# A change to a kernel

A Trainium2 kernel in Tile for eight cores. Each change is traced through the code before it is run; then its result is given, and at the end why.

## The inputs

From the reference program:

~~~python
D_MODEL = 1024
BATCH = 1
SEQ = 1024
DEPTH = 1
HEAD_DIM = 64
ATTN_HEADS = 8
ATTN_KV_HEADS = 2
ATTN_GROUP = ATTN_HEADS // ATTN_KV_HEADS
WINDOW = 128
ATTN_WIDTH = ATTN_HEADS * HEAD_DIM
ATTN_KV_WIDTH = ATTN_KV_HEADS * HEAD_DIM
RET_HEADS = 4
RET_HEAD_DIM = 128
RET_WIDTH = RET_HEADS * RET_HEAD_DIM
RET_CHUNK = 128
PEER_HEADS = 8
PEER_N_KEYS = 128
PEER_N_EXPERTS = PEER_N_KEYS * PEER_N_KEYS
PEER_QUERY_DIM = 256
PEER_HALF_DIM = PEER_QUERY_DIM // 2
PEER_TOPK = 16
PEER_BLOCK = 128
DEEPNORM_ALPHA = (2 * DEPTH) ** 0.25
DEEPNORM_BETA = (8 * DEPTH) ** -0.25
LN_EPS = 1e-5
GN_EPS = 1e-5
IN_SPLITS = (ATTN_WIDTH, ATTN_KV_WIDTH, ATTN_KV_WIDTH, RET_WIDTH, RET_WIDTH, RET_WIDTH, RET_WIDTH, D_MODEL, D_MODEL)
IN_WIDTH = sum(IN_SPLITS)
V_COLUMN_GROUPS = (2, 5)
kernel_name = "hybrid_swa_retention_peer_deepnorm"
_drawn_inputs = setup_float32
def setup_float32(seed: int = 0) -> dict:
    key = jax.random.key(0)
    ks = jax.random.split(key, 16)
    f32 = jnp.float32
    def normal(k, shape, scale):
        return jax.random.normal(k, shape, f32) * scale
    col_scale = np.concatenate([np.full((w,), DEEPNORM_BETA if i in V_COLUMN_GROUPS else 1.0, np.float32)
                                for i, w in enumerate(IN_SPLITS)])
    return {
        "x": normal(ks[0], (BATCH, SEQ, D_MODEL), 1.0),
        "w_in": normal(ks[1], (DEPTH, D_MODEL, IN_WIDTH), D_MODEL ** -0.5) * jnp.asarray(col_scale),
        "attn_sinks": normal(ks[2], (DEPTH, ATTN_HEADS), 0.5),
        "ret_gn_gain": 1.0 + normal(ks[3], (DEPTH, RET_WIDTH), 0.02),
        "w_attn_branch": normal(ks[4], (DEPTH, ATTN_WIDTH, D_MODEL), DEEPNORM_BETA * ATTN_WIDTH ** -0.5),
        "w_ret_branch": normal(ks[5], (DEPTH, RET_WIDTH, D_MODEL), DEEPNORM_BETA * RET_WIDTH ** -0.5),
        "w_out": normal(ks[6], (DEPTH, D_MODEL, D_MODEL), DEEPNORM_BETA * D_MODEL ** -0.5),
        "ln_mix_gain": 1.0 + normal(ks[7], (DEPTH, D_MODEL), 0.02),
        "ln_mix_bias": normal(ks[8], (DEPTH, D_MODEL), 0.02),
        "w_peer_query": normal(ks[9], (DEPTH, D_MODEL, PEER_HEADS * PEER_QUERY_DIM), D_MODEL ** -0.5),
        "peer_sub_keys": normal(ks[10], (DEPTH, 2, PEER_N_KEYS, PEER_HALF_DIM), PEER_HALF_DIM ** -0.5),
        "peer_down": normal(ks[11], (DEPTH, PEER_N_EXPERTS, D_MODEL), D_MODEL ** -0.5),
        "peer_up": normal(ks[12], (DEPTH, PEER_N_EXPERTS, D_MODEL), DEEPNORM_BETA),
        "ln_ffn_gain": 1.0 + normal(ks[13], (DEPTH, D_MODEL), 0.02),
        "ln_ffn_bias": normal(ks[14], (DEPTH, D_MODEL), 0.02),
    }
def setup_float32(seed=0):
    import zlib
    import numpy as np
    out = dict(_drawn_inputs(seed))
    spreads = {}
    factors = {'attn_sinks': 4.683, 'ret_gn_gain': 5.16, 'ln_ffn_gain': 2.741, 'ln_ffn_bias': 2.873}
    for name, (base, spread) in spreads.items():
        noise = np.random.default_rng([zlib.crc32(name.encode()), seed]).standard_normal(out[name].shape)
        drawn = base * np.exp(spread * noise) if base else spread * noise
        out[name] = __import__('jax').numpy.asarray(drawn.astype(out[name].dtype))
    for name, factor in factors.items():
        out[name] = (out[name] * factor).astype(out[name].dtype)
    return out
def setup_inputs():
    return {k: jnp.asarray(v).astype(jnp.bfloat16) for k, v in setup_float32(0).items()}
~~~

## The kernel

This version passes the check below. Parts that the changes do not touch are left out, as marked.

~~~python
import contextlib
import ml_dtypes
import numpy as np
import concourse.bass as bass
import concourse.tile as tile
from concourse import mybir
AF = mybir.ActivationFunctionType
ALU = mybir.AluOpType
AX = mybir.AxisListType
BF = mybir.dt.bfloat16
FH = mybir.dt.float16
F32 = mybir.dt.float32
U32 = mybir.dt.uint32
GRP = [list(range(8))]
ALPHA = 2.0 ** 0.25
EPS = 1e-5
def input_shard_spec():
    return {}
def _tables():
    h = np.arange(4, dtype=np.float64)
    lg = np.log1p(-(2.0 ** (-5.0 - h)))
    pos = np.arange(128, dtype=np.float64)
# ... lines 23 to 46 left out
def kernel(tc, ins, outs):
# ... lines 48 to 61 left out
    NH = 3
    NS = 2
    NC = 8 - NH
    ND = 8 - NS
# ... lines 66 to 69 left out
    V, S, G, T, D = nc.vector, nc.scalar, nc.gpsimd, nc.tensor, nc.sync
    with tc.sbuf_pool(name="c", bufs=1) as gp, \
         tc.tile_pool(name="dr", bufs=1, space=bass.MemoryType.DRAM) as dp, \
         tc.psum_pool(name="pq", bufs=1) as pq, \
         tc.manual_schedule(), contextlib.ExitStack() as es:
        es1 = contextlib.ExitStack()
        cp = es1.enter_context(tc.sbuf_pool(name="p1", bufs=1))
        def ps(dt=F32, shape=(128, 512)):
            return pq.tile(list(shape), dt, name="ps", tag="ps", bufs=7)
        ident = gp.tile([128, 128], BF, name="ident")
        xall = cp.tile([128, 8, 1024], BF, name="xall", tag="w16")
# ... lines 81 to 84 left out
        winA = cp.tile([128, 8, 352], BF, name="winA", tag="winA")
# ... lines 86 to 89 left out
        xp = cp.tile([128, 1024], BF, name="xp", tag="xp")
        D.dma_start(out=xp[:], in_=x_d[0, bass.ds(prev * 128, 128), :])
        wkv = cp.tile([128, 8, 256], BF, name="wkv", tag="wkv")
        D.dma_start(out=wkv[:], in_=win[:, :, 512:768])
        winB = cp.tile([128, 8, 256], BF, name="winB", tag="wB")
        D.dma_start(out=winB[:], in_=win[:, :, bass.ds(pid * 256 + 2816, 256)])
        identh = gp.tile([128, 128], FH, name="identh")
        D.dma_start(out=identh[:], in_=t_idh[:, :])
        tab3 = cp.tile([128, 3, 512], FH, name="tab3")
        D.dma_start(out=tab3[:], in_=t_tab[:, :, :, :].rearrange("p a h t -> p a (h t)"))
        nd = cp.tile([128, 256], BF, name="nd")
        D.dma_start(out=nd[:], in_=t_nd[bass.ds(pid, 1), :, :].rearrange("a p f -> (a p) f"))
        wts = cp.tile([128, 7, 4], FH, name="wts")
        D.dma_start(out=wts[:].rearrange("p m h -> p (m h)"), in_=t_w[bass.ds(pid, 1), :, :].rearrange("a p f -> (a p) f"))
        sink = cp.tile([128, 8], BF, name="sink")
        D.dma_start(out=sink[:], in_=ins["attn_sinks"][0:1, :].to_broadcast([128, 8]))
        gng = cp.tile([128, 512], BF, name="gng")
        D.dma_start(out=gng[:], in_=ins["ret_gn_gain"][0:1, :].to_broadcast([128, 512]))
        xc = cp.tile([128, 1024], BF, name="xc")
        D.dma_start(out=xc[:], in_=x_d[0, bass.ds(pid * 128, 128), :])
        lgr = cp.tile([16, 128], BF, name="lgr")
        D.dma_start(out=lgr[0:8, :], in_=ins["ln_mix_gain"][0].rearrange("(k p) -> k p", p=128))
        D.dma_start(out=lgr[8:16, :], in_=ins["ln_mix_bias"][0].rearrange("(k p) -> k p", p=128))
        sub = cp.tile([128, 2, 128], BF, name="sub")
        D.dma_start(out=sub[:], in_=ins["peer_sub_keys"][0].rearrange("a n d -> n a d"))
        wab = cp.tile([128, 4, 1024], BF, name="wab")
        D.dma_start(out=wab[:], in_=ins["w_attn_branch"][0].rearrange("(k p) n -> p k n", p=128))
        mhalf = gp.tile([128, 8], F32, name="mhalf")
        V.memset(mhalf[:], -0.5)
        hsA = cp.tile([128, 8, 352], FH, name="hsA", tag="hsA")
        hsB = cp.tile([128, 8, 256], FH, name="hsB")
        hA = cp.tile([128, 8, 352], FH, name="hA")
        hB = cp.tile([128, 8, 256], FH, name="hB")
        ckv = cp.tile([128, 512], BF, name="ckv")
        ckva = cp.tile([128, 8, 512], BF, name="ckva", tag="ckva")
        x1T = gp.tile([128, 8, 128], FH, name="x1T")
        x1A = gp.tile([128, 8, 8, 128], FH, name="x1A", tag="x16")
        with tc.collective(replica_groups=GRP, shared_outs=[hA[:], hB[:], ckva[:], x1A[:]], sems=4) as cc:
            xT = gp.tile([128, 8, 1024], BF, name="xT", tag="xT16")
            def tx(b):
                pt = ps(BF, (128, 8, 128))
                for k in range(8):
                    T.transpose(pt[:, k, :], xall[:, b, k * 128:(k + 1) * 128], ident[:])
                V.tensor_copy(xT[:, :, b * 128:(b + 1) * 128], pt[:])
            def mm_pe(b):
                p = ps()
                for k in range(8):
                    T.matmul(p[:, :256], xT[:, k, b * 128:(b + 1) * 128], winB[:, k, :], start=(k == 0), stop=(k == 7))
                return p
            def mm_b(b, eng):
                eng(hsB[:, b, :], mm_pe(b)[:, :256])
# ... lines 141 to 153 left out
            wrb = cp.tile([128, 4, 1024], BF, name="wrb")
# ... lines 155 to 158 left out
            idS = cp.tile([128, 8, 128], BF, name="idS")
            for h in range(8):
                V.tensor_scalar(idS[:, h, :], ident[:], 2.0 ** (-(h + 1)), None, op0=ALU.mult)
            nsk = cp.tile([128, 8], F32, name="nsk")
            V.tensor_scalar(nsk[:], sink[:], -1.0, None, op0=ALU.mult)
            xpT = cp.tile([128, 8, 128], BF, name="xpT")
# ... lines 165 to 169 left out
            kaT = cp.tile([128, 256], FH, name="kaT")
            vp = cp.tile([128, 128], FH, name="vp")
# ... lines 172 to 182 left out
            lgc = cp.tile([128, 16], F32, name="lgc")
            skT = gp.tile([128, 2, 128], BF, name="skT")
# ... lines 185 to 187 left out
            qv = cp.tile([128, 4, 2, 64], FH, name="qv")
            V.tensor_copy(qv[:], fa[:, 0:512].rearrange("p (g m d) -> p m g d", g=2, m=4))
            kdec = cp.tile([128, 512], FH, name="kdec")
            V.tensor_tensor(kdec[:], fa[:, 1280:1792], tab3[:, 1, :], op=ALU.mult)
            vr = fa[:, 1792:2304]
            pt = ps(FH, (128, 8, 128))
            for m in range(4):
                T.transpose(pt[:, m, :], qv[:, m].rearrange("p g d -> p (g d)"), identh[:])
            T.transpose(pt[:, 4, :], fa[:, 512:640], identh[:])
            qaT = cp.tile([128, 4, 128], FH, name="qaT")
            S.mul(qaT[:], pt[:, 0:4, :], 0.125)
            pc = ps()
            for h in range(4):
                T.matmul(pc[:, h * 128:(h + 1) * 128], kdec[:, h * 128:(h + 1) * 128], vr[:, h * 128:(h + 1) * 128], start=True, stop=True)
            V.tensor_copy(ckv[:].rearrange("p (e h) -> p h e", h=4), pc[:].rearrange("p (h e) -> p h e", h=4))
            V.tensor_copy(kaT[:, 128:256], pt[:, 4, :])
# ... lines 204 to 206 left out
            wo = cp.tile([128, 8, 1024], BF, name="wo", tag="w16")
# ... lines 208 to 211 left out
            wqt = [gp.tile([128, 1, 2048], BF, name="wq%d" % q, tag="w4%d" % q) for q in range(4)]
            wqt += [gp.tile([128, 2, 2048], BF, name="wq%d" % q, tag="w8%d" % q) for q in range(2)]
            wq = [t[:, q, :] for t in wqt for q in range(t.shape[1])]
            def load_wq(ks):
                for k in ks:
                    D.dma_start(out=wq[k], in_=ins["w_peer_query"][0, k * 128:(k + 1) * 128, :])
# ... lines 218 to 223 left out
            qrT = cp.tile([128, 4, 128], FH, name="qrT")
            V.tensor_scalar(qrT[:], ptr[:, 0:4, :], 128.0 ** -0.5, None, op0=ALU.mult)
            krT = cp.tile([128, 4, 128], FH, name="krT")
            S.copy(krT[:], ptr[:, 4:8, :])
            fg = cp.tile([128, 512], F32, name="fg")
            G.tensor_tensor(fg[:], fa[:, 2304:2816], gng[:], op=ALU.mult)
            mx = cp.tile([128, 8], F32, name="mx")
            nmx = cp.tile([128, 8], F32, name="nmx")
            pr = cp.tile([128, 8, 256], FH, name="pr", tag="pr")
            sums = cp.tile([128, 8], F32, name="sums")
# ... lines 234 to 255 left out
            esk = cp.tile([128, 8], F32, name="esk")
            V.tensor_tensor(esk[:], nmx[:], nsk[:], op=ALU.subtract)
            S.activation(esk[:], esk[:], AF.Exp)
            tg = cp.tile([128, 512], FH, name="tg")
# ... lines 260 to 263 left out
            qrD = cp.tile([128, 4, 128], FH, name="qrD")
# ... lines 265 to 268 left out
            rP = cp.tile([128, 4, 128], FH, name="rP")
# ... lines 270 to 272 left out
            prT = cp.tile([128, 16, 128], FH, name="prT", tag="winA")
            gsil = cp.tile([128, 512], F32, name="gsil")
            pro = [ps(), ps()]
            def tr_pr(q4):
                p = ps(FH, (128, 8, 128))
                for j in range(8):
                    hd, s = (q4 * 8 + j) // 2, j % 2
                    T.transpose(p[:, j, :], pr[:, hd, s * 128:(s + 1) * 128], identh[:])
                S.copy(prT[:, q4 * 8:(q4 + 1) * 8, :], p[:])
# ... lines 282 to 285 left out
            for h in range(4):
                T.matmul(po(h), rP[:, h, :], vr[:, h * 128:(h + 1) * 128], start=True, stop=False)
                for m in range(7):
                    T.matmul(po(h), qrD[:, h, :], ckv4[:, m, :, h], start=False, stop=(m == 6))
            st = cp.tile([128, 4, 6], F32, name="st")
            mv = cp.tile([128, 4, 2], F32, name="mv")
            rstd = cp.tile([128, 4], F32, name="rstd")
            rn = cp.tile([128, 512], F32, name="rn")
            ret = cp.tile([128, 512], FH, name="ret")
# ... lines 295 to 304 left out
            rsum = cp.tile([128, 8], F32, name="rsum")
# ... lines 306 to 323 left out
            dst0 = cp.tile([128, 4, 1024], BF, name="dst0", tag="ckva")
# ... lines 325 to 327 left out
            lng = cp.tile([128, 1024], BF, name="lng")
            D.dma_start(out=lng[:], in_=ins["ln_mix_gain"][0:1, :].to_broadcast([128, 1024]))
            lnb = cp.tile([128, 1024], BF, name="lnb")
            D.dma_start(out=lnb[:], in_=ins["ln_mix_bias"][0:1, :].to_broadcast([128, 1024]))
            pos = gp.tile([128, 240], U32, name="pos")
            D.dma_start(out=pos[:], in_=t_pos[0:1, :].to_broadcast([128, 240]))
            attn = cp.tile([128, 8, 64], FH, name="attn")
            V.tensor_tensor(attn[:], pav[:].rearrange("p (h d) -> p h d", h=8),
                            rsum[:].unsqueeze(2).to_broadcast([128, 8, 64]), op=ALU.mult)
            aT = cp.tile([128, 8, 128], FH, name="aT")
            af = attn[:].rearrange("p h d -> p (h d)")
            th = cp.tile([128, 2, 1024], FH, name="th", tag="pr")
            tab = cp.tile([128, 2, 1024], FH, name="tab", tag="hsA")
            dwa = gp.tile([128, 8, 8, 128], BF, name="dwa", tag="xT16")
            dwT = [dwa[:, q] for q in range(8)]
            def trans_pe(src, tag="ps"):
                p = pq.tile([128, 8, 128], BF, name=tag, tag=tag, bufs=1 if tag == "sp" else 7)
                for k in range(8):
                    T.transpose(p[:, k, :], src[:, k * 128:(k + 1) * 128], ident[:])
                return p
            def trans(i, src, tag="ps"):
                S.copy(dwT[i], trans_pe(src, tag)[:])
            pa, pb = [ps(), ps()], [ps(), ps()]
            def branch(p, w, c0, hf):
                for c in range(4):
                    T.matmul(p[hf][:], aT[:, c0 + c, :], w[:, c, hf * 512:(hf + 1) * 512], start=(c == 0), stop=(c == 3))
# ... lines 354 to 371 left out
            mg = cp.tile([128, 1024], FH, name="mg")
            mgT = cp.tile([128, 8, 128], FH, name="mgT")
# ... lines 374 to 393 left out
            z1 = cp.tile([128, 1024], F32, name="z1", tag="wB")
            s6 = cp.tile([128, 4, 6], F32, name="s6")
# ... lines 396 to 399 left out
            m2 = cp.tile([128, 2], F32, name="m2")
            V.bn_aggr(m2[:], s6[:])
            r1 = cp.tile([128, 1], F32, name="r1")
            V.tensor_scalar(r1[:], m2[:, 1:2], EPS, None, op0=ALU.add)
            G.tensor_tensor(r1[:], r1[:], mhalf[:, 0:1], op=ALU.pow)
            nb = cp.tile([128, 1], F32, name="nb")
            V.scalar_tensor_tensor(nb[:], m2[:, 0:1], -1.0, r1[:], op0=ALU.mult, op1=ALU.mult)
            x1n = cp.tile([128, 1024], FH, name="x1n")
# ... lines 408 to 420 left out
        x1h = gp.tile([128, 1024], FH, name="x1h")
        G.tensor_tensor(x1h[:], x1n[:], lng[:], op=ALU.mult)
        G.tensor_tensor(x1h[:], x1h[:], lnb[:], op=ALU.add)
        blk = gp.tile([128, 128], F32, name="blk")
        gb2 = gp.tile([128, 2, 128], BF, name="gb2")
        sel = gp.tile([128, 24], FH, name="sel")
        x1p = gp.tile([128, 8, 128], FH, name="x1p")
        pk3 = gp.tile([128, 3, 8, 16], FH, name="pk3")
        pT = gp.tile([128, 3, 128], FH, name="pT")
        x1d = dp.tile([128, 1024], FH, name="x1d")
        qT = cp.tile([128, 16, 128], FH, name="qT", tag="wkv")
        hs_ = gp.tile([128, 16, 128], F32, name="hs_", tag="hs")
        def query(h):
            p = ps()
            for j in range(2):
                for k in range(8):
                    T.matmul(p[:, j * 128:(j + 1) * 128], wq[k][:, (h * 2 + j) * 128:(h * 2 + j + 1) * 128], x1T[:, k, :],
                             start=(k == 0), stop=(k == 7))
            S.copy(qT[:, h * 2:h * 2 + 2, :], p[:, 0:256].rearrange("p (a t) -> p a t", a=2))
        def score(h):
            p = ps()
            for j in range(2):
                T.matmul(p[:, j * 128:(j + 1) * 128], qT[:, h * 2 + j, :], skT[:, j, :], start=True, stop=True)
            V.scalar_tensor_tensor(hs_[:, h * 2:h * 2 + 2, :].bitcast(U32), p[:, 0:256].rearrange("p (a t) -> p a t", a=2).bitcast(U32),
                                   0xFFFFFF80, pos[:, 0:128].unsqueeze(1).to_broadcast([128, 2, 128]),
                                   op0=ALU.bitwise_and, op1=ALU.bitwise_or)
        hv = gp.tile([128, 16, 16], F32, name="hv")
        def top16(rows, vals):
            for r, v in zip(rows, vals):
                V.max(v[:, 0:8], r)
            for r, v in zip(rows, vals):
                V.match_replace(r, v[:, 0:8], r, -3e38)
            for r, v in zip(rows, vals):
                V.max(v[:, 8:16], r)
        def top_half(h):
            top16([hs_[:, h * 2 + u, :] for u in range(2)], [hv[:, h * 2 + u, :] for u in range(2)])
# ... lines 457 to 474 left out
        dwT += [t[:, q] for t in [gp.tile([128, 2, 8, 128], BF, name="dwT%d" % q, tag="w4%d" % q) for q in range(4)] for q in range(2)]
        es1.close()
        p2 = es.enter_context(tc.sbuf_pool(name="p2", bufs=1, reuse_waits="tile"))
        io = p2.tile([128, 128, 16], FH, name="io")
        act = p2.tile([128, 16, NC, 128], FH, name="act")
        uw = p2.tile([128, 16, 1024], BF, name="uw")
        grv = [p2.tile([128, 8, 256], FH, name="grv%d" % c) for c in range(ND)]
        yrv = [p2.tile([128, 8, 128], BF, name="yrv%d" % c, tag="yrv", bufs=ND) for c in range(ND)]
        orb = p2.tile([128, 8, 256], BF, name="orb")
        orw = [orb[(c - ND) * 64:(c - ND + 1) * 64] for c in range(ND, 8)]
        orv = [t[0:64].bitcast(BF) for t in grv] + orw
        es3 = contextlib.ExitStack()
        p3 = es3.enter_context(tc.sbuf_pool(name="p3", bufs=1, reuse_waits="tile"))
        dst = []
        def load_down(q):
            t = p3.tile([128, 2, 1024], BF, name="dst%d" % q, tag="dst", bufs=3)
            D.dma_start(out=t[:], in_=dsrc[:, bass.ds(pid * 16 + 4 + q * 2, 2), :])
            dst.append(t)
        for q in range(3):
            load_down(q)
        def down(i, mid=None):
            for hf in range(2):
                if hf and mid:
                    mid()
                p = ps()
                for k in range(8):
                    T.matmul(p[:, 0:64 * NC], dwT[i][:, k, :], x1A[:, hf * 4:(hf + 1) * 4, k, 0:16 * NC],
                             start=(k == 0), stop=(k == 7))
                S.activation(act[:, i].rearrange("p c (r t) -> p r c t", r=8)[:, hf * 4:hf * 4 + 4],
                             p[:, 0:64 * NC].rearrange("p (r c t) -> p r c t", r=4, c=NC), AF.Gelu)
        hi = p3.tile([128, 16, 16], U32, name="hi")
        cand = p3.tile([128, 8, 112], F32, name="cand")
# ... lines 507 to 523 left out
        eiA = p2.tile([128, NH, 16], U32, name="eiA")
        gcA = p2.tile([128, NH, 16], F32, name="gcA")
        eiF = p3.tile([128, NH, 16], F32, name="eiF")
        pick = p3.tile([128, 2, NH, 8, 16], FH, name="pick")
# ... lines 528 to 531 left out
        def own_head(o, p, cs):
            n = cs.stop - cs.start
            t = p3.tile([128, NH, 8, 16], F32, name="own", tag="own")
            V.tensor_tensor(t[:, cs], p[:, cs.start * 128:cs.stop * 128].rearrange("p (c h k) -> p c h k", c=n, h=8),
                            sel[:, 0:8].unsqueeze(1).unsqueeze(3).to_broadcast([128, n, 8, 16]), op=ALU.mult)
            r = o if o is gcA else eiF
            V.tensor_reduce(r[:, cs], t[:, cs].rearrange("p c h k -> p c k h"), axis=AX.X, op=ALU.add)
            if r is eiF:
                V.tensor_copy(o[:, cs], r[:, cs])
        def pick_index():
            p = ps()
            for c in range(NH):
                for a in range(2):
                    T.matmul(p[:, c * 128:(c + 1) * 128], pick[:, 1 - a, c].rearrange("p h t -> p (h t)"), hk(a),
                             start=(a == 0), stop=(a == 1))
            own_head(eiA, p, slice(0, 1))
            own_head(eiA, p, slice(1, NH))
        def pick_gate():
            p = ps()
            for c in range(NH):
                T.matmul(p[:, c * 128:(c + 1) * 128], pick[:, 0, c].rearrange("p h t -> p (h t)"), hk(2), start=True, stop=True)
            own_head(gcA, p, slice(0, NH))
        def step(i, mid=None):
            if i < 6:
                trans(4 + 2 * i, dst[i][:, 0, :])
                trans(5 + 2 * i, dst[i][:, 1, :])
                if i + 3 < 6:
                    load_down(i + 3)
            down(i, mid)
        tv = p3.tile([128, 8, 16], F32, name="tv")
        for h in range(0, 8, 2):
            top16([cand[:, h + u, :] for u in range(2)], [tv[:, h + u, :] for u in range(2)])
        gt = p3.tile([128, 8, 16], F32, name="gt")
        step(0)
        hie = gp.tile([128, 16, 16, 16], FH, name="hie", tag="hs")
        for a in range(2):
            G.tensor_copy(hie[:, a * 8:a * 8 + 8], hi[:].rearrange("p (h a) s -> p a h s", a=2)[:, a].unsqueeze(3).to_broadcast([128, 8, 16, 16]))
        step(1)
        step(2)
        usrc = ins["peer_up"][0].rearrange("(i j) d -> j i d", j=128)[:, bass.ds(pid * 16, 16), :]
        def load_up(b4):
            D.dma_start(out=uw[:, b4 * 4:(b4 + 1) * 4, :], in_=usrc[:, b4 * 4:(b4 + 1) * 4, :])
        for b4 in range(4):
            load_up(b4)
        ab = p3.tile([128, 2, 128], U32, name="ab")
        tif = tv[:].rearrange("p h k -> p (h k)").bitcast(U32)
        V.tensor_scalar(ab[:, 0, :], tif, 4, 15, op0=ALU.logical_shift_right, op1=ALU.bitwise_and)
        V.tensor_scalar(ab[:, 1, :], tif, 15, None, op0=ALU.bitwise_and)
        abh = p3.tile([128, 2, 8, 16], FH, name="abh")
        V.tensor_copy(abh[:].rearrange("p a h k -> p a (h k)"), ab[:])
        oh = gp.tile([128, 16, 16, 16], FH, name="oh", tag="w80")
        abk = abh[:].rearrange("p a h k -> p (a h) k")
        for rs in (slice(0, 4), slice(4, 16)):
            V.tensor_tensor(oh[:, rs], abk[:, rs].unsqueeze(2).to_broadcast([128, rs.stop - rs.start, 16, 16]),
                            io[:, 0:16, :].unsqueeze(1).to_broadcast([128, rs.stop - rs.start, 16, 16]), op=ALU.is_equal)
        V.tensor_tensor(gt[:], tv[:], tv[:, :, 0:1].to_broadcast([128, 8, 16]), op=ALU.subtract)
        step(3)
        S.activation(gt[:], gt[:], AF.Tanh, scale=0.5)
        G.tensor_tensor(oh[:, 0:4], oh[:, 0:4], hie[:, 0:4], op=ALU.mult)
        V.tensor_tensor(oh[:, 4:16], oh[:, 4:16], hie[:, 4:16], op=ALU.mult)
        for w in (8, 4, 2):
            V.tensor_tensor(oh[:, :, 0:w, :], oh[:, :, 0:w, :], oh[:, :, w:2 * w, :], op=ALU.add)
        V.tensor_tensor(pk3[:, 0:2].rearrange("p a h k -> p (a h) k"), oh[:, :, 0, :], oh[:, :, 1, :], op=ALU.add)
        step(4)
        step(5, pick_index)
        gbuf = {}
        ring = []
        def gather(c, k, up_row):
            t = ring.pop(0)
            G.indirect_dma_start(out=t, out_offset=None, in_=ins["peer_up" if up_row else "peer_down"][0],
                                 in_offset=bass.IndirectOffsetOnAxis(ap=eiA[:, c - NC, k:k + 1], axis=0))
            if up_row:
                rows.append((c, k, t, slot[0]))
            else:
                gbuf[c, k] = t
        rows = []
        def more(tag, n=4):
            t = gp.tile([128, n, 1024], BF, name="gring_" + tag, tag=tag)
            ring.extend(t[:, q, :] for q in range(n))
        todo = [(c, k) for c in range(NC, 8) for k in range(16)]
        gq = [(c, k, False) for c, k in todo] + [(c, k, True) for c in range(ND, 8) for k in range(16)]
        slot = [-1]
        def feed(n):
            for _ in range(n):
                if gq and ring:
                    gather(*gq.pop(0))
        more("hs")
        feed(4)
        gq_ = p3.tile([128, 8, 16], F32, name="gq_")
        V.tensor_scalar(gq_[:], gt[:], -1.0, 1.0, op0=ALU.mult, op1=ALU.add)
        V.reciprocal(gq_[:], gq_[:])
        V.scalar_tensor_tensor(gt[:], gt[:], 1.0, gq_[:], op0=ALU.add, op1=ALU.mult)
        gs = p3.tile([128, 8], F32, name="gs")
        V.tensor_reduce(gs[:], gt[:], axis=AX.X, op=ALU.add)
        V.reciprocal(gs[:], gs[:])
        V.tensor_tensor(gt[:], gt[:], gs[:].unsqueeze(2).to_broadcast([128, 8, 16]), op=ALU.mult)
        V.tensor_copy(pk3[:, 2], gt[:])
        step(6)
        step(7)
        pick_gate()
        pt = ps(FH, (128, 8, 128))
        for a in range(3):
            T.transpose(pt[:, a, :], pk3[:, a].rearrange("p h k -> p (h k)"), identh[:])
        V.tensor_copy(pT[:], pt[:, 0:3, :])
        es3.close()
        p4 = es.enter_context(tc.sbuf_pool(name="p4", bufs=1, reuse_waits="tile"))
        with tc.collective(replica_groups=GRP, shared_outs=[t[:] for t in grv + yrv + [orb]], sems=24) as cc:
            xr, gc, acc = {}, {}, {}
            for c in range(NC, 8):
                gc[c] = gcA[:, c - NC, :]
                cs = slice(c * 16, (c + 1) * 16)
                xr[c] = p4.tile([128, 1024], FH, name="xr%d" % c, tag="xr", bufs=2)
                D.dma_start(out=xr[c][:], in_=x1d[cs, :].unsqueeze(0).to_broadcast([8, 16, 1024]))
                acc[c] = p4.tile([128, 16], F32, name="acc%d" % c)
                V.memset(acc[c][:], 0.0)
            wd, spb, last = {}, {}, {}
            zrow = p4.tile([1, 128], FH, name="zrow")
            V.memset(zrow[:], 0.0)
            def spread(c):
                V.tensor_tensor(gl[c][:], gl[c][:], gc[c], op=ALU.mult)
                wd[c] = p4.tile([128, 16, 16], FH, name="wd%d" % c)
                V.tensor_tensor(wd[c][:], gl[c][:].unsqueeze(2).to_broadcast([128, 16, 16]),
                                sel[:, 8:24].unsqueeze(1).to_broadcast([128, 16, 16]), op=ALU.mult)
            def sparse_up(c, k, t):
                if k == 0:
                    spb[c] = pq.tile([128, 512], F32, name="sp", tag="sp", bufs=1)
                    T.matmul(spb[c][:, 0:128], identh[0:1, :], zrow[:], start=True, stop=False)
                for j in range(8):
                    T.matmul(spb[c][:, j * 16:(j + 1) * 16], t[:, j * 128:(j + 1) * 128], wd[c][:, k, :],
                             start=False, stop=(k == 15 and j == 7))
                ring.append(t)
                if k == 15:
                    ysb[c] = p4.tile([128, 128], FH, name="ysb", tag="ysb", bufs=1)
                    S.copy(ysb[c][:].rearrange("p (t j) -> p j t", j=8), spb.pop(c)[:, 0:128].rearrange("p (j t) -> p j t", j=8))
                    fs[c] = slot[0] + 1
            ysb, fs = {}, {c: 2 * c + 2 + (c < 3 or c == 5) for c in range(ND)}
            HOLD = 10
            def sparse(lag):
                n = 0
                while rows and n < 6 and len(rows) + len(gq) > HOLD and rows[0][3] <= slot[0] - lag and rows[0][0] in wd and done[rows[0][0]] + 2 <= slot[0]:
                    c, k, t, _ = rows.pop(0)
                    sparse_up(c, k, t)
                    n += 1
            def dot(c, k):
                t = gbuf.pop((c, k))
                ring.append(t)
                pd = p4.tile([128, 1024], FH, name="pd", tag="pd", bufs=3)
                if k % 8 == 7:
                    V.scalar_tensor_tensor(pd[:], t, 1.0, xr[c][:], op0=ALU.mult, op1=ALU.mult, accum_out=acc[c][:, k:k + 1])
                else:
                    V.tensor_tensor(pd[:], t, xr[c][:], op=ALU.mult)
                    S.activation(pd[:], pd[:], AF.Copy, accum_out=acc[c][:, k:k + 1])
            gl, Ls, pw = {}, {}, {}
            def weigh_gelu(c):
                gl[c] = p4.tile([128, 16], F32, name="gl", tag="gl", bufs=2)
                S.activation(gl[c][:], acc[c][:], AF.Gelu)
            def weigh_mask(c):
                V.tensor_tensor(gl[c][:], gl[c][:], gc[c], op=ALU.mult)
                Ls[c] = p4.tile([128, 8, 16], FH, name="L", tag="L", bufs=2)
                V.tensor_tensor(Ls[c][:], gl[c][:].unsqueeze(1).to_broadcast([128, 8, 16]),
                                sel[:, 0:8].unsqueeze(2).to_broadcast([128, 8, 16]), op=ALU.mult)
            def weigh_mm(c):
                pw[c] = ps()
                T.matmul(pw[c][:, 0:16], Ls.pop(c)[:].rearrange("p h k -> p (h k)"), sel[:, 8:24], start=True, stop=True)
            def weigh_put(c):
                V.tensor_copy(pT[:, 2, c * 16:(c + 1) * 16], pw.pop(c)[:, 0:16])
            AB = {}
            At = gp.tile([128, 2, 128, 16], FH, name="At", tag="w80")
            Bt = gp.tile([128, 2, 128, 16], FH, name="Bt", tag="w81")
            def onehot(c):
                A, B = At[:, c % 2], Bt[:, c % 2]
                ts_ = slice(c * 16, (c + 1) * 16)
                bc = lambda a: pT[:, a, ts_].unsqueeze(1).to_broadcast([128, 128, 16])
                V.tensor_tensor(A, io[:], bc(0), op=ALU.is_equal)
                V.tensor_tensor(A, A, bc(2), op=ALU.mult)
                V.tensor_tensor(B, io[:], bc(1), op=ALU.is_equal)
                AB[c] = (A, B)
            def gates(c):
                A, B = AB.pop(c)
                gs_ = p4.tile([128, 8, 16, 16], FH, name="gs_", tag="gs_", bufs=2)
                gv = gs_[:].rearrange("p r i t -> p (r i) t")
                for t4 in range(4):
                    p = ps()
                    for j in range(4):
                        t = t4 * 4 + j
                        T.matmul(p[:, j * 128:(j + 1) * 128], B[:, :, t], A[:, :, t], start=True, stop=True)
                    if c < NC:
                        S.copy(gv[:, :, t4 * 4:(t4 + 1) * 4], p[:].rearrange("p (t i) -> p i t", t=4))
                    else:
                        S.copy(gs_[:, :, t4 * 4:(t4 + 1) * 4, :], p[:].rearrange("p (t r i) -> p r t i", t=4, r=8))
                cc.remote_dma_broadcast_einops(grv[c][:], gs_[:].rearrange("p r i t -> p r (i t)"),
                                               remote_sem=cc.sems[c], rearrange="R p S x -> S p R x")
                cc.wait_inc(cc.sems[c], 16, acquire=[grv[c][:]])
            def mult(c, i0=0, i1=16):
                a = act[:, i0:i1, c, :].rearrange("p i (r t) -> p i r t", r=8)
                g = grv[c][:].rearrange("p r (i t) -> p i r t", i=16)[:, i0:i1]
                V.tensor_tensor(a, a, g, op=ALU.mult)
            ups = {}
            def fin_all(qs):
                for q in qs:
                    fin_mean(q)
                for q in qs:
                    fin_norm(q)
                    if slot[0] < 10 or q >= ND:
                        late.append(q)
                    else:
                        fin_out(q)
            def up(c, dh, mid):
                if dh == 0:
                    ups[c] = p4.tile([128, 1024], BF, name="part", tag="part", bufs=2)
                part = ups[c]
                n = 256 if c == ND - 1 and dh else 512
                w = lambda i: act[:, i, c, :] if c < NC else grv[c][:].rearrange("p r (t i) -> p (r t) i", i=16)[:, :, i]
                for d0 in range(dh * 512, dh * 512 + 512, n):
                    p = ps()
                    for i in range(16):
                        if i == 6 and c == 5 and n == 512 or i == 12 and d0 == 512 and n == 256:
                            fin_all(mid)
                        T.matmul(p[:, 0:n], w(i), uw[:, i, d0:d0 + n], start=(i == 0), stop=(i == 15))
                    (S.copy if dh == 0 or d0 > 512 else V.tensor_copy)(part[:, d0:d0 + n], p[:, 0:n])
                if dh:
                    cc.remote_dma_broadcast_einops(yrv[c][:], part[:], remote_sem=cc.sems[8 + c],
                                                   rearrange="R (S t) (c f) -> S (t c) R f", sizes=dict(c=8))
                    cc.wait_inc(cc.sems[8 + c], 16, acquire=[yrv[c][:]])
                if c < 5:
                    fin_all(mid)
            fin, late = {}, []
            def fin_sum(c):
                if c >= ND:
                    p = ps()
                    fin[c] = {"p": p[:, 0:64].bitcast(FH), "b": p}
                    T.transpose(fin[c]["p"], ysb[c][:], identh[:])
                    return
                if c in (2, 3, 4):
                    fin[c] = {}
                    return
                p = ps()
                fin[c] = {"p": p[:, 0:128], "b": p}
                for r in range(8):
                    T.matmul(p[:, 0:128], ident[:], yrv[c][:, r, :], start=(r == 0), stop=(r == 7))
            def fin_z(c):
                f = fin[c]
                f["z"] = p4.tile([128, 128], F32, name="z", tag="z", bufs=3)
                sq = p4.tile([128, 128], F32, name="sq", tag="sq", bufs=1)
                f["ss"] = p4.tile([128, 2], F32, name="ss", tag="ss", bufs=3)
                if "p" not in f:
                    f["p"] = f["z"][:]
                    V.tensor_reduce(f["p"], yrv[c][:].rearrange("p r f -> p f r"), axis=AX.X, op=ALU.add)
                V.scalar_tensor_tensor(f["z"][:], x1p[:, c, :], ALPHA, f["p"], op0=ALU.mult, op1=ALU.add,
                                       accum_out=f["ss"][:, 0:1])
                V.scalar_tensor_tensor(sq[:], f["z"][:], 1.0, f["z"][:], op0=ALU.mult, op1=ALU.mult, accum_out=f["ss"][:, 1:2])
            def fin_mean(c):
                fin[c]["pm"] = (fin[c].get("b") or ps())[:, 128:130]
                T.matmul(fin[c]["pm"], blk[:], fin[c]["ss"][:], start=True, stop=True)
            def fin_norm(c):
                f = fin[c]
                z, pm = f["z"], f["pm"]
                vr = f["vr"] = p4.tile([128, 1], F32, name="vr_", tag="vr_", bufs=3)
                V.tensor_scalar(vr[:], pm[:, 0:1], pm[:, 0:1], -EPS, op0=ALU.mult, op1=ALU.add)
                V.scalar_tensor_tensor(vr[:], pm[:, 1:2], 1.0, vr[:], op0=ALU.mult, op1=ALU.subtract)
                G.tensor_tensor(vr[:], vr[:], mhalf[:, 0:1], op=ALU.pow)
                V.scalar_tensor_tensor(z[:], z[:], pm[:, 0:1], gb2[:, 0, :], op0=ALU.subtract, op1=ALU.mult)
            def fin_out(c):
                f = fin.pop(c)
                z, vr = f["z"], f["vr"]
                ob = p4.tile([128, 128], BF, name="ob", tag="ob", bufs=2)
                V.scalar_tensor_tensor(ob[:], z[:], vr[:], gb2[:, 1, :], op0=ALU.mult, op1=ALU.add)
                cc.remote_dma_broadcast_einops(orv[c], ob[:], remote_sem=cc.sems[16 + c], repeat="R (q c) f -> S q R (c f)", sizes=dict(c=2))
                cc.wait_inc(cc.sems[16 + c], 16, acquire=[orv[c]])
                D.dma_start(out=out[0].flatten().rearrange("(r c q f) -> c q r f", r=8, c=8, q=64)[c], in_=orv[c])
            done = {}
            def dots(n):
                for _ in range(n):
                    if todo and todo[0] in gbuf:
                        c, k = todo.pop(0)
                        dot(c, k)
                        if k == 15:
                            done[c] = slot[0]
            onehot(0)
            more("xT16", 8)
            feed(8)
            step(8)
            step(9)
            more("w40", 2)
            feed(2)
            dots(2)
            gates(0)
            step(10)
            dots(2)
            feed(4)
            onehot(1)
            step(11)
            more("w41", 2)
            feed(2)
            dots(2)
            feed(2)
            step(12)
            dots(2)
            feed(2)
            gates(1)
            onehot(2)
            step(13)
            more("w42", 2)
            feed(2)
            dots(2)
            feed(2)
            step(14)
            mult(0, 0, 13)
            dots(2)
            feed(2)
            onehot(3)
            gates(2)
            step(15)
            more("w43", 2)
            more("x16", 8)
            feed(8)
            mult(0, 13, 16)
            mult(1)
            dots(2)
            feed(4)
            for k in done:
                weigh_gelu(k)
            for s_ in range(12):
                slot[0] = s_
                c, dh = s_ // 2, s_ % 2
                for q in sorted(fs):
                    if s_ == fs[q] + 1:
                        fin_z(q)
                mid = [q for q in sorted(fs) if s_ == fs[q] + 1 + (q < 3)]
                if not dh and 1 <= c < NC - 1:
                    mult(c + 1)
                for k in done:
                    if k < ND and s_ == done[k] + 3:
                        weigh_put(k)
                dots(2)
                if s_ == 10:
                    spread(7)
                while late:
                    fin_out(late.pop(0))
                if s_ == 1:
                    onehot(4)
                for k in list(done):
                    if k >= ND:
                        if s_ == done[k] + 1 and s_ < 10:
                            spread(k)
                        continue
                    if s_ == done[k] + 1:
                        weigh_mask(k)
                    if s_ == max(done[k], 0) + 6:
                        onehot(k)
                dots(1)
                if s_ == 11:
                    sparse(2)
                up(c, dh, mid)
                dots(1 - s_ % 2)
                feed(5 if s_ < 4 else 4 if s_ < 6 else 7)
                if s_ < 11:
                    sparse(3)
                if s_ in (0, 3):
                    gates(3 + s_ // 3)
                for k in list(done):
                    if s_ == done[k]:
                        weigh_gelu(k)
                    elif k < ND and s_ == done[k] + 2:
                        weigh_mm(k)
                    elif k < ND and s_ == max(done[k], 0) + 7:
                        gates(k)
                for q in sorted(fs, reverse=True):
                    if s_ == fs[q]:
                        fin_sum(q)
            def rest(n):
                for _ in range(n):
                    sparse_up(*rows.pop(0)[:3])
            feed(len(gq))
            while late:
                fin_out(late.pop(0))
            assert rows and rows[0][0] == 7
            assert done[7] == 9
            rest(len(rows))
            fin_sum(7)
            fin_sum(5)
            fin_z(7)
            fin_z(5)
            fin_mean(7)
            fin_mean(5)
            fin_norm(7)
            fin_norm(5)
            fin_out(7)
            fin_out(5)
~~~

## The check

Each version is built for the chip and then run in the instruction-level simulator with its race detector on. The run must end, and the outputs must be finite and agree with the reference within bounds. A version can fail by a data race, a semaphore race, a deadlock, NaN or inf, wrong values, a read of memory that it has not written, or a refusal by the build. The simulator fills memory that was never written with NaN and refuses most reads of bytes that still belong to an earlier tile. Tile gives a tile its slot at its first write; tiles of one tag take their slots in the order in which the code first writes them, while other ready work may be reordered; a deadlock over slots is found when the kernel is built. The race detector takes semaphore waits and drains, with what follows from them, as order. Queue order serves between TensorE's matmuls and transposes, except in the row-tile case below; on another engine it does not order a compute instruction's write after an earlier compute instruction's read, whatever the distance. It also counts as data races, when nothing orders them, two engines on one PSUM bank and 32-partition quadrant, reads included; two matmuls from different row tiles of one tiling mode into one bank and quadrant; and two Pool instructions in which different Q7 cores both read or both write the same 16 partitions, the cores being counted from each operand's start partition. A wait on an engine's compute instruction covers its earlier compute instructions. Most reads of SBUF or PSUM bytes last written under another tensor's name are refused, padding included.

## Change 1, to the kernel above

~~~diff
--- before.py
+++ after.py
@@ -762,7 +762,7 @@
                     fin[c] = {"p": p[:, 0:64].bitcast(FH), "b": p}
                     T.transpose(fin[c]["p"], ysb[c][:], identh[:])
                     return
-                if c in (2, 3, 4):
+                if c in (2, 3):
                     fin[c] = {}
                     return
                 p = ps()
@@ -866,7 +866,7 @@
                 dots(2)
                 if s_ == 10:
                     spread(7)
-                while late:
+                while late and s_ != 10:
                     fin_out(late.pop(0))
                 if s_ == 1:
                     onehot(4)
~~~

### Trace

1. Hunk 1: `if c in (2, 3, 4):` becomes `(2, 3)`, so `fin_sum(4)` takes a `ps()` bank (tag "ps", 7 slots) and sums `yrv[4]` by eight matmuls with `ident`. `fin[4]` gains "p" and "b", and `fin_z(4)` skips its `tensor_reduce`. Hunk 2: `while late and s_ != 10:` skips the drain of `late` in trip 10. It moves `fin_out` calls, and with them the last reads of tags "z" (3 slots) and "vr_" (3), and the writes of "ob" (2).

2. Slots of the finish stages. `fs = 2*c + 2 + (c < 3 or c == 5)` gives fs[0..5] = 3, 5, 7, 8, 10, 13. `fin_z` runs in trip fs+1; `mid` in trip fs+1+(q<3). So z0 is in trip 4, z1 in 6, z2 in 8, z3 in 9, z4 in 11, z5 after the loop. `mid` is 0 at 5, 1 at 7, [2, 3] at 9, 4 at 11.

3. fs[6] depends on `sparse_up`, so the ring is counted. Tiles: 4+8+2+2+2+2+8 = 28. Seven `dots(2)` before the loop make 14 dots and 42 gathers. Each even trip does 4 dots, each odd trip 3: 18, 21, 25, 28, 32, 35, 39, 42, 46, 48. Thus done[5] = 0, done[6] = 4, done[7] = 9, which agrees with `assert done[7] == 9`.

4. Gathers after trips 0 to 5: 46, 49, 53, 56, 60, 63. Up rows (beyond 48) by trip 1 to 5: 1, 5, 8, 12, 15; the sixteenth row of c=6 carries label 6. At trip 6 `done[6] + 2 <= 6` holds and labels up to 3 qualify (8 rows), so the limit of 6 takes k=0..5. Trip 7, labels up to 4: k=6..11. Trip 8, labels up to 5: k=12..14. Trip 9, label 6: k=15, with 17 rows left against `HOLD = 10`. So `fs[c] = slot[0] + 1` gives fs[6] = 10. The final `assert rows and rows[0][0] == 7` agrees.

5. Does hunk 1 break PSUM? In trip 10 `sorted(fs, reverse=True)` runs `fin_sum(6)`, then `fin_sum(4)`, each with its own bank. `fin_mean` puts its result in columns 128:130 of the same bank; its `start=True` clears bits, not data, and as the Trainium skill says for PSUM, the data columns stay. Sum and mean are ordered through `ss`. Both banks are last read in or before `fin_norm` in trip 11, with few `ps()` calls between; seven slots suffice. Operands are bf16 `ident` and bf16 `yrv[4]`, the form c=0 and 1 use.

6. Is `yrv[4]` written first? `up(4, 1)` in trip 9 broadcasts it, and `cc.wait_inc(cc.sems[8 + c], 16, acquire=[yrv[c][:]])` precedes the trip 10 matmuls. That closes the read, and every core sends before its PE waits.

7. Hunk 2: `late` at the start of trip 10. In trip 9 `up(4, 1, [2, 3])` ends in `fin_all(mid)`; `slot[0] < 10` appends 2 and 3. Before the change trip 10 emptied them. Now they stay until the loop in trip 11.

8. What comes first in trip 11? The top of the body is `for q in sorted(fs): if s_ == fs[q] + 1: fin_z(q)`. With fs[4] = fs[6] = 10 this calls `fin_z(4)` and `fin_z(6)`. Only afterwards, past `dots(2)`, does `while late` reach `fin_out(2)`.

9. Tag "z", three slots in first-write order z0 A, z1 B, z2 C, z3 A, z4 B, z6 C. z0's `fin_out` is in trip 6, before z3; z1's in trip 8, before z4. z6 needs C, whose z2 is still to be read by `V.scalar_tensor_tensor(ob[:], z[:], vr[:], ...)` in `fin_out(2)`. z3 is unread as well, and z4 was written just before with its use in `up`. All three slots are held.

10. Can another engine free C? The last reader of z2 is a VectorE instruction written after the VectorE write of z6, under `tc.manual_schedule()`. VectorE's queue is strict FIFO, so z6's write waits for an instruction behind it. Only hoisting `fin_out(2)` over `fin_z(6)` would avoid that; a manual schedule speaks against it, though how far that schedule holds is left open here.

11. Other tags: ss2 is last read by `fin_mean(2)` in trip 9, so "ss" is free. vr_4 and vr_6 come after the drain. "ob" is written one after another with no hold. Only "z" is short.

12. Ranking: the PE sum of c=4 is sound. The skipped drain leaves z2, z3 and z4 live when z6 is first written, a cycle over the "z" slots that the build should report. The forecast is a deadlock.

Verdict before the run: it deadlocks (chance of passing: 10 in 100).

### Result

The version deadlocked.

~~~text
concourse.bass_interp.DeadlockException: Deadlock detected!
Tile z_2730 (needed by I-2733, InstTensorScalarPtr from kernel.py::780) is waiting for a slot of tag 'z' (without tag= or offset=, a tile's tag is its name) of pool 'p4' (bufs=3); all of that tag's slots are held by z_2551, z_2635, z_2725.
If the tiles on a line above must be live at the same time, raise bufs= for their tag or give some of them another tag.
Core 0, ins I-2734, InstTensorScalarPtr from kernel.py::782 deadlocked waiting for instruction I-2733, InstTensorScalarPtr from kernel.py::780 to complete in instruction I-2734
Core 0, ins I-2736, InstTensorScalarPtr from kernel.py::798 deadlocked waiting for instruction I-2734, InstTensorScalarPtr from kernel.py::782 to start in instruction I-2736
Core 0, ins I-2737, InstRemoteDMABroadcastHostgenTriggerAnt from kernel.py::799 deadlocked waiting for instruction I-2736, InstTensorScalarPtr from kernel.py::798 to complete in instruction I-2737
Core 0, ins I-2738, InstRemoteWaitInc from kernel.py::800 deadlocked waiting for instruction I-2737, InstRemoteDMABroadcastHostgenTriggerAnt from kernel.py::799 to complete in instruction I-2738
Core 0, ins I-2739, InstDMACopy from kernel.py::801 deadlocked waiting for instruction I-2738, InstRemoteWaitInc from kernel.py::800 to complete in instruction I-2739
Core 0, ins I-2741, InstTensorScalarPtr from kernel.py::798 deadlocked waiting for instruction I-2736, InstTensorScalarPtr from kernel.py::798 to start in instruction I-2741
Core 0, ins I-2742, InstRemoteDMABroadcastHostgenTriggerAnt from kernel.py::799 deadlocked waiting for instruction I-2741, InstTensorScalarPtr from kernel.py::798 to complete in instruction I-2742
Core 0, ins I-2742, InstRemoteDMABroadcastHostgenTriggerAnt from kernel.py::799 deadlocked waiting for instruction I-2738, InstRemoteWaitInc from kernel.py::800 to start in instruction I-2742
[cut]
~~~

## Trying a fix

Steps 8 to 10 found it: z_2730 is z6, and the holders z_2551, z_2635 and z_2725 are z2, z3 and z4. The guard on `while late` set it off. With trip 10's skip kept, trip 11 can drain before `fin_z`; a fourth slot would need more room in `p4`.

~~~diff
--- before.py
+++ after.py
@@ -855,4 +855,6 @@
                 slot[0] = s_
                 c, dh = s_ // 2, s_ % 2
+                while late and s_ != 10:
+                    fin_out(late.pop(0))
                 for q in sorted(fs):
                     if s_ == fs[q] + 1:
@@ -867,6 +869,4 @@
                 if s_ == 10:
                     spread(7)
-                while late and s_ != 10:
-                    fin_out(late.pop(0))
                 if s_ == 1:
                     onehot(4)
~~~

In trip 11 `fin_out(2)` and `fin_out(3)` now precede `fin_z(4)` and `fin_z(6)`, so z6 finds its slot released. Trip 10 still skips the drain and c=4 keeps its sum on TensorE. Trips 6 and 8 drain slightly earlier, after their scale factors were computed. No memory is added. The remaining risk is a fault around the new PSUM sum or the moved broadcasts that the deadlock hid. Chance of passing: 88 in 100.

The patched version passed the check.

The pass confirms that z6 finds a slot once trip 11 drains `late` first, with trip 10's drain still skipped and c=4 still summed on TensorE; the patched version was not run on a chip. The patch cures the fault. It gives up the order in which `fin_z` preceded `fin_out` in trips 6, 8 and 11. `bufs=3` on tag "z" is another place to mend; neither hunk of the change was run alone.

## Why change 1 failed

A tile takes its slot at its first write, and the slot's previous tile has to be released first. If the releasing read is issued behind that write on one in-order engine, neither can proceed. The first half is the check's slot rule; the second holds here because `tc.manual_schedule()` keeps the written order on VectorE, whose queue is strict FIFO. Before the change the unconditional `while late:` emptied the list in trip 10, ahead of both `fin_z` calls of trip 11.

On a chip. The build stops while the instructions are being ordered, so no program exists and nothing reaches a chip.

The trace in hindsight. The right cause was reached, and steps 7 to 9 decided it. Recounted against the code, these agree: fs = 3, 5, 7, 8, 10, 13; 28 ring tiles; 14 dots and 42 gathers before the loop; done = 0, 4, 9; 15 up rows by trip 5; 17 rows left in trip 9; fs[6] = 10.

Step 10 left open how far `tc.manual_schedule()` holds. The message settles it for this case: `fin_out(2)` is not hoisted over `fin_z(6)`. The message also names "z" as the tag short of slots, as step 11 found. Step 5's reading, that the TensorE sum of c=4 is sound, holds in the patched version, which keeps that sum and passed.

To carry over. When a change delays the call holding the last read of a slotted tile, count the tiles of that tag live at each first write that now comes before that call. If they fill the tag's slots, check whether the freeing read is issued after that write on the same in-order engine, or waits through other instructions for that write or for one issued behind it.
